# A change to a kernel

A Trainium2 kernel in raw Bass. Each change is traced through the code before it is run; then its result is given, and at the end why.

## The inputs

From the reference program:

~~~python
D_MODEL = 1024
BATCH = 1
SEQ = 256
DEPTH = 1
CONV_CH = D_MODEL
CONV_WIDTH = 31
N_HEADS = 16
HEAD_DIM = 64
ATTN_DIM = N_HEADS * HEAD_DIM
DILATION_GROUPS = ((128, 1), (512, 4), (2048, 16))
ATTN_BLOCK = 128
D_FF = 2816
FFN_CONV_WIDTH = 3
EPS = 1e-6
SPLITS = (2 * CONV_CH, 2 * CONV_CH + ATTN_DIM, 2 * CONV_CH + 2 * ATTN_DIM, 2 * CONV_CH + 3 * ATTN_DIM)
IN_COLS = 2 * CONV_CH + 3 * ATTN_DIM + 2 * D_MODEL
MLA_HEADS = 8
MLA_NOPE_DIM = 64
MLA_ROPE_DIM = 32
MLA_QK_DIM = MLA_NOPE_DIM + MLA_ROPE_DIM
MLA_V_DIM = 64
MLA_WIDTH = MLA_HEADS * MLA_V_DIM
MLA_Q_RANK = 384
MLA_KV_RANK = 256
ROPE_THETA = 10000.0
Q_BLOCK = 128
GLA_HEADS = 4
GLA_DV = D_MODEL // 2
GLA_DK = GLA_DV // 2
GLA_HEAD_K = GLA_DK // GLA_HEADS
GLA_HEAD_V = GLA_DV // GLA_HEADS
GLA_GATE_RANK = 16
GLA_GATE_TAU = 16.0
GLA_CHUNK = 64
D_FF_2 = -(-8 * D_MODEL // (3 * 256)) * 256
NORM_EPS = 1e-6
D_IN = sum(IN_SIZES)
_drawn_inputs = setup_inputs
def setup_inputs(seed=0):
    out = dict(first_inputs(seed))
    for name, value in second_inputs(seed + 1).items():
        if name != "x":
            out[name + "_2"] = value
    return out
def setup_inputs(seed=0):
    import zlib
    import numpy as np
    out = dict(_drawn_inputs(seed))
    spreads = {}
    factors = {'gate_b': 8.0,
     'conv_b': 2.963,
     'q_norm_g': 3.24,
     'k_norm_g': 2.852,
     'ffn_conv_b': 3.359,
     'ln_mix_2': 4.66,
     'mla_norm_cq_2': 8.0,
     'mla_norm_ckv_2': 8.0,
     'gla_b_gate_2': 5.179,
     'gla_norm_2': 8.0,
     'ln_ffn_2': 13.862,
     'final_norm_2': 8.072}
    for name, (base, spread) in spreads.items():
        noise = np.random.default_rng([zlib.crc32(name.encode()), seed]).standard_normal(out[name].shape)
        drawn = base * np.exp(spread * noise) if base else spread * noise
        out[name] = __import__('jax').numpy.asarray(drawn.astype(out[name].dtype))
    for name, factor in factors.items():
        out[name] = (out[name] * factor).astype(out[name].dtype)
    return out
~~~

## The kernel

This version passes the check below. Parts that the changes do not touch are left out, as marked.

~~~python
from contextlib import ExitStack
import numpy as np
import concourse.bass as bass
from concourse import mybir
F32 = mybir.dt.float32
F32R = mybir.dt.float32r
I32 = mybir.dt.int32
U32 = mybir.dt.uint32
ALU = mybir.AluOpType
ACT = mybir.ActivationFunctionType
P = 128
S = 256
D = 1024
KD = D // P
# ... lines 15 to 23 left out
NSQ = 6
# ... lines 25 to 96 left out
    for key, name, cols, kt in stream_jobs():
# ... lines 98 to 120 left out
    for key, _, cols, kt, at in placed:
# ... lines 122 to 126 left out
    for key, (kt, at, w) in where.items():
# ... lines 128 to 139 left out
def conv_plan():
# ... lines 141 to 156 left out
    for c in range(CONV_END + 1):
        quota = (2.2 if c < 12 else 3.2 if c < 24 else 2.6 if c < 34 else 3.7, 2.0 if c < 34 else 1.8)
        for n, side in enumerate((2, 1)):
# ... lines 160 to 165 left out
    for n, side in enumerate((2, 1)):
        some(n, side, 1000, CONV_END + 1)
    return beside[0], beside[1], done
NORMS = {"n1": (8, 0, 0), "cs": (8, 1, 0), "n2": (8, 0, 1), "mix": (8, 1, 0), "cq": (3, 0, 1), "ckv": (2, 1, 0),
         "ffn": (8, 0, 0), "fin": (8, 1, 1)}
# ... lines 171 to 173 left out
def norm_counts():
    steps = {"sq": lambda k, n: 4 if k == "n1" else n, "add": lambda k, n: 3 if k == "n1" else n - 2 + (k in ALL_ADDED), "sum": lambda k, n: 1, "rms": lambda k, n: 1,
             "nt": lambda k, n: n * (k not in ("cs", "fin")), "nhi": lambda k, n: n * (k not in ("cs", "fin")),
             "nlo": lambda k, n: n * (k not in ("cs", "fin")),
# ... lines 178 to 186 left out
def sq_slot(inst, i):
    return SQ_AT.get(inst, 0) + (0 if inst == "ckv" else (i - 1) % NSQ)
def nt_slot(inst, i):
    return (NT_AT.get(inst, 0) + i) % NSQ
# ... lines 191 to 204 left out
def two_blocks(nc, ws, x, vecs, pos, w_gate2, tabs, masks, out):
# ... lines 206 to 217 left out
    with ExitStack() as st:
        def sem(name):
            return st.enter_context(nc.semaphore(name))
        def sb(c, name, shape, dt=F32):
            return c.enter_context(nc.sbuf_tensor(name, shape, dt))
# ... lines 223 to 226 left out
        X = sb(st, "X", [P, KD, S])
# ... lines 228 to 233 left out
        ones = sb(st, "ones", [P, P])
        bd = sb(st, "bd", [P, P])
        ident = sb(st, "ident", [P, P])
        rst = sb(st, "rst", [P, 2, 512])
        sq = sb(st, "sq", [P, NSQ, S])
        sqa = sb(st, "sqa", [P, 2, S])
# ... lines 240 to 257 left out
        late = st.enter_context(ExitStack())
        rope = sb(late, "rope", [P, 3, S])
        wg2 = sb(late, "wg2", [80, S])
        caus = sb(late, "caus", [P, S])
        with ExitStack() as c:
            fx = sb(c, "fx", [P, FT, 2, S], F32R)
# ... lines 264 to 269 stand in the diff
            cx = sb(c, "cx", [P, 5, 2, S], F32R)
            mv = sb(c, "mv", [P, 2, 4, 2, 64])
            gv = sb(c, "gv", [P, 2, 512])
            GA2 = sb(c, "GA2", [P, KD, S])
            GB2 = sb(c, "GB2", [P, KD, S])
            gq = sb(c, "gq", [P, 2, S])
# ... lines 276 to 309 left out
        def vec(name, i=0):
            return vc[:, V[name] + i:V[name] + i + 1]
# ... lines 312 to 316 left out
        s_x = [sem(f"s_x{i}") for i in range(4)]
        s_vg, s_half = sem("s_vg"), [sem(f"s_half{i}") for i in range(HALVED)]
        s_vc, s_wg2, s_caus, s_msk, s_pos, s_out = (sem(n) for n in (
            "s_vc", "s_wg2", "s_caus", "s_msk", "s_pos", "s_out"))
        s_raw = [sem(f"s_raw{i}") for i in range(NRAW)]
        s_tb = [sem(f"s_tb{i}") for i in range(3)]
        s_hi, s_lo, s_mm = sem("s_hi"), sem("s_lo"), sem("s_mm")
        s_bank = [sem(f"s_bank{i}") for i in range(8)]
        s_con, s_cst = sem("s_con"), sem("s_cst")
        s_sq, s_add, s_sum, s_rms, s_nt, s_nhi, s_nlo = (sem(n) for n in (
            "s_sq", "s_add", "s_sum", "s_rms", "s_nt", "s_nhi", "s_nlo"))
        s_xgh, s_xgl = sem("s_xgh"), sem("s_xgl")
        s_eg, s_ci = sem("s_eg"), sem("s_ci")
        s_tapv, s_prod, s_tapg = sem("s_tapv"), sem("s_prod"), sem("s_tapg")
        s_g0 = sem("s_g0")
        s_hsq, s_hsum, s_hr, s_hsc = sem("s_hsq"), sem("s_hsum"), sem("s_hr"), sem("s_hsc")
        s_sc, s_exp, s_rec, s_nrm, s_tr, s_pv, s_ohi = (
            [sem(f"{n}{a}") for a in range(2)] for n in ("s_sc", "s_exp", "s_rec", "s_nrm", "s_tr", "s_pv", "s_ohi"))
        s_ca, s_ctanh, s_cg, s_chi, s_clo = (sem(n) for n in ("s_ca", "s_ctanh", "s_cg", "s_chi", "s_clo"))
        s_mix, s_mixh, s_mixl, s_mixv = (
            [sem(f"{n}{a}") for a in range(2)] for n in ("s_mix", "s_mixh", "s_mixl", "s_mixv"))
        s_t1, s_t2, s_row = sem("s_t1"), sem("s_t2"), sem("s_row")
        s_tanh, s_mul, s_gat, s_fhi, s_flg, s_flv = (
            [sem(f"{n}{a}") for a in range(2)] for n in ("s_tanh", "s_mul", "s_gat", "s_fhi", "s_flg", "s_flv"))
        s_rot, s_sin, s_glr, s_rk, s_dl, s_da, s_ds = (sem(n) for n in (
            "s_rot", "s_sin", "s_glr", "s_rk", "s_dl", "s_da", "s_ds"))
        s_pad = sem("s_pad")
        s_fs, s_fe, s_ql, s_pr, s_dec, s_dk, s_tk, s_cu, s_go = (sem(n) for n in (
            "s_fs", "s_fe", "s_ql", "s_pr", "s_dec", "s_dk", "s_tk", "s_cu", "s_go"))
# ... lines 346 to 351 stand in the diff
        HI = [c + 1 + min(c + 1, HALVED) for c in range(n_chunks)]
        def half(h):
            return slice(h * CW // 2, (h + 1) * CW // 2)
        def gated_half(i):
            return (s_ci, i + 1) if i < EARLY else BANK[("av", i), 0]
        ACC = {i: px[3][:, S * (n % 2):S * (n % 2) + S] for n, i in enumerate(CONV_V)}
# ... lines 358 to 368 left out
        BANK, px_of = {}, {}
        QK = [(w, i) for i in range(KD) for w in ("q", "k")]
        QKG = QK + [("g", n) for n in range(16)]
        FILL1 = attention_fills(NH + 4, range(10, 32))
        FILL2 = attention_fills(MH + 5, [[("g2", n)] for n in range(7, 16)] +
                                [[("go", i), ("go", i + 1)] for i in range(0, KD, 2)])
        SILUS = {3: (0, 1, 2), 4: (3, 4, 5), 5: (6, 7)}
# ... lines 376 to 382 stand in the diff
            return (s_row, n + 1) if f == 0 and n < 4 else BANK[keys, 0]
        def low_done(f, i):
            return (s_flg[f], i + 1) if i < FT - 2 else (s_flv[f], i - FT + 3)
        def mix_low_done(a, i):
            return (s_mixl[a], i + 1) if i < MIX_G else (s_mixv[a], i - MIX_G + 1)
        def scaled_tile(inst, i):
            return sqa[:, i - NSQ, :] if inst in SPARE and i >= NSQ else sq[:, nt_slot(inst, i), :]
        block = st.enter_context(nc.Block())
        @block.tensor
        def _(e):
            uses, turn, seen = [0] * 8, {}, [-1]
            JOBS, SMALL, VALUES, LINEAR = (0, 1, 2, 3), (4, 5, 6), (7,), (4, 5, 6, 7)
            FEW = (0, 1, 2)
            def take(key, ring):
                n = turn[ring] = turn.get(ring, -1) + 1
                b = ring[n % len(ring)]
                if uses[b]:
                    e.wait_ge(s_bank[b], uses[b])
                uses[b] += 1
                BANK[key] = (s_bank[b], uses[b])
                px_of[key] = px[b]
                return px[b]
            def job(key, xs, ready=None, rings=None):
                kt, at_, w = WHERE[key]
                rings = rings or (JOBS, JOBS)
                banks = [take((key, t), rings[t]) for t in range(1 if w == 1 else 2)]
                for k in range(kt):
# ... lines 410 to 420 left out
                    if key in WIDE:
                        b = banks[0]
                        e.matmul(b[:, :], H, both, start=first, stop=False, skip_group_check=True)
                        m = e.matmul(b[:, S:2 * S], L, xh, start=False, stop=end, skip_group_check=True)
# ... lines 425 to 429 left out
                    else:
                        for t in range(2):
                            b, ts = banks[t], slice(t * P, t * P + P)
# ... lines 433 to 437 left out
            def sums(inst, ring=SMALL):
                n, half, _ = NORMS[inst]
                b = take(("sum", inst), ring)
                e.wait_ge(s_con, 1)
                if inst == "n1":
                    e.wait_ge(s_add, 3)
                    e.matmul(b[:, 0:S], ones[:, :], sqa[:, 0, :], start=True, stop=False, skip_group_check=True)
                    e.matmul(b[:, 0:S], ones[:, :], sqa[:, 1, :], start=False, stop=True, skip_group_check=True).then_inc(
                        s_sum, 1)
                    return
                if inst in ALL_ADDED:
                    e.wait_ge(s_add, FROM["add"][inst] + n - 1)
                    e.matmul(b[:, 0:S], ones[:, :], sqa[:, half, :], start=True, stop=True, skip_group_check=True).then_inc(
                        s_sum, 1)
                    return
                e.wait_ge(s_add, FROM["add"][inst] + n - 2)
                e.matmul(b[:, 0:S], ones[:, :], sqa[:, half, :], start=True, stop=False, skip_group_check=True)
                e.wait_ge(s_sq, FROM["sq"][inst] + n)
                e.matmul(b[:, 0:S], ones[:, :], sq[:, sq_slot(inst, n - 1), :], start=False, stop=True,
                         skip_group_check=True).then_inc(s_sum, 1)
            def normed(inst):
                def ready(k):
                    e.wait_ge(s_nlo, FROM["nlo"][inst] + k + 1)
                return ready
            def scores(a, h, q_, k_):
                b = take(("sc", a, h), SMALL)
                e.matmul(b[:, 0:S], q_[:, P:S], k_[:, 0:S], start=True, stop=True, skip_group_check=True)
                e.matmul(b[:, S:S + P], q_[:, 0:P], k_[:, 0:P], start=False, stop=True, skip_group_check=True).then_inc(
                    s_sc[a], 1)
            def pair_scores(i):
                bs = [take(("sc", 0, 2 * i + par), SMALL) for par in range(2)]
                heads = [(bs[par], Q[64 * par:64 * par + 64, i, :], K[64 * par:64 * par + 64, i, :]) for par in range(2)]
                for b, q_, k_ in heads:
                    e.matmul(b[:, 0:S], q_[:, P:S], k_[:, 0:S], start=True, stop=True, skip_group_check=True)
                for b, q_, k_ in heads:
                    e.matmul(b[:, S:S + P], q_[:, 0:P], k_[:, 0:P], start=False, stop=True, skip_group_check=True).then_inc(
                        s_sc[0], 1)
            def turn_probs(a, h, sP_):
                j = h % 3
                b = take(("tr", a, h), SMALL)
# ... lines 478 to 482 left out
            def pair_values(a, i, vt, sT_):
                b = take(("pv", a, i), VALUES)
# ... lines 485 to 487 left out
                for par in range(2):
                    e.matmul(rows[par][:, 0:S], vt[:, 0, i, par, :], sT_[:, par, 0:S], start=True, stop=False,
                             skip_group_check=True)
                for par in range(2):
                    m = e.matmul(rows[par][:, P:S], vt[:, 1, i, par, :], sT_[:, par, S:384], start=False, stop=True,
                                 skip_group_check=True)
                m.then_inc(s_pv[a], 1)
            def head_sums(m):
                b = take(("hs", m), SMALL if m < 8 else VALUES if m < 15 else FEW)
# ... lines 497 to 502 left out
            for _ in range(WARM):
                e.matmul(px[VALUES[0]][:, 0:P], ones[:, :], ones[:, :], start=True, stop=True, skip_group_check=True)
# ... lines 505 to 551 left out
            def gained(inst):
                def ready(k):
                    e.wait_ge(s_xgl, FROM["xgl"][inst] + k + 1)
# ... lines 555 to 587 left out
            e.matmul(b[:, S:2 * S], wg2[64:80, P:2 * P], glr[64:80, :], start=False, stop=True,
                     skip_group_check=True).then_inc(s_dl, 1)
# ... lines 590 to 594 left out
            def products(n):
                bs = [take(("pr", n, par), LINEAR) for par in range(2)]
# ... lines 597 to 601 left out
                for i in range(4):
                    p_, t = i // 2, i % 2
                    for par in range(2):
                        o = 64 * par
                        if n == 0:
                            m = e.matmul(bs[par][:, i * P:i * P + P], gk[o:o + 64, p_, t * P:t * P + P],
                                         gq[o:o + 64, p_, t * P:t * P + P], start=(i == 0), stop=True,
                                         skip_group_check=True)
                        else:
                            m = e.matmul(bs[par][:, i * 64:i * 64 + 64], KL[n % 2][o:o + 64, p_, t * P:t * P + P],
                                         QLf[n % 2][o:o + 64, i * 64:i * 64 + 64], start=(i == 0), stop=True,
                                         skip_group_check=True)
                m.then_inc(s_pr, 1)
            def turn_keys():
                b = take("tk", LINEAR)
# ... lines 617 to 621 left out
            def chunk_sums():
                bs = [take(("cu", ci), LINEAR) for ci in range(3)]
# ... lines 624 to 626 left out
                for p_, ci in ((0, 0), (0, 1), (1, 0), (1, 1), (0, 2), (1, 2)):
                    o, t = 64 * (ci % 2), ci // 2
                    m = e.matmul(bs[ci][:, p_ * S:p_ * S + S], kd[o:o + 64, t, p_ * P:p_ * P + P],
                                 gv[o:o + 64, t, p_ * S:p_ * S + S], start=(p_ == 0), stop=True, skip_group_check=True)
                    if p_ == 1:
                        m.then_inc(s_cu, 1)
            def linear_out():
                bs = [take(("lo", par), LINEAR) for par in range(2)]
# ... lines 635 to 638 left out
                for par in range(2):
                    b = bs[par]
                    for p_ in range(2):
                        h = 2 * p_ + par
                        for t in range(2):
                            e.matmul(b[:, p_ * S + t * P:p_ * S + t * P + P], gv[:, t, h * P:h * P + P],
                                     at[:, par, (2 * p_ + t) * P:(2 * p_ + t) * P + P],
                                     start=(p_ == 0 and t == 0), stop=False, skip_group_check=True)
                for p_ in range(2):
                    for ci in range(1, 4):
                        for par in range(2):
                            o = 64 * par
                            m = e.matmul(bs[par][:, p_ * S + ci * 64:p_ * S + ci * 64 + 64], gs[o:o + 64, ci - 1, p_, :],
                                         qL[o:o + 64, p_, ci * 64:ci * 64 + 64], start=False, stop=True,
                                         skip_group_check=True)
                            if p_ == 1 and ci == 3:
                                m.then_inc(s_go, 1)
            def linear_sums():
                for pr in range(2):
                    b = take(("gs", pr), LINEAR)
                    e.wait_ge(s_gsq, 2 * pr + 2)
                    for n in range(2):
                        m = e.matmul(b[:, n * S:n * S + S], ones[:, :], sq[:, 2 * pr + n, :], start=(n == 0), stop=True,
                                     skip_group_check=True)
# ... lines 663 to 715 left out
            for i in range(KD):
                job(("mo", i), AX2, heads2_out if i == 0 else None)
            def mixed2(k):
                e.wait_ge(s_mixh[1], k + 1)
                e.wait_ge(*mix_low_done(1, k))
# ... lines 721 to 727 stand in the diff
            def half_high(n, h):
                e.wait_ge(s_raw[n] if h else s_half[n], 16)
                e.activation(whi[:, n, half(h)], raw[:, n, half(h)], ACT.Copy).then_inc(s_hi, 1)
            def highs(c):
                while made[0] <= min(c, n_chunks - 1):
# ... lines 733 to 737 left out
                    e.activation(whi[:, n % NSL, :], raw[:, n % NRAW, :], ACT.Copy).then_inc(s_hi, 1)
# ... lines 739 to 741 left out
            def square(inst, i, tile):
                n, half, _ = NORMS[inst]
                to = sqa[:, half, :] if i == 0 else sq[:, sq_slot(inst, i), :]
                if i > NSQ:
                    e.wait_ge(s_add, FROM["add"][inst] + i - NSQ)
                e.activation(to, tile, ACT.Square).then_inc(s_sq, 1)
            def rms(inst, n):
                R = rst[:, NORMS[inst][2], 0:S]
                e.wait_ge(s_sum, FROM["sum"][inst] + 1)
                e.activation(R, px_of["sum", inst][:, 0:S], ACT.Ln, bias=vec("eps"), scale=1.0 / n).then_inc(
                    BANK["sum", inst][0], 1)
                e.wait_ge(*BANK["sum", inst])
                e.activation(R, R, ACT.Exp, scale=-0.5).then_inc(s_rms, 1)
            def high_tiles(inst, n, to, behind=None):
                for i in range(n):
                    e.wait_ge(s_nt, FROM["nt"][inst] + i + 1)
                    if behind:
                        e.wait_ge(s_mm, BLOCKS[behind, i])
                    e.activation(to[:, i, 0, :], scaled_tile(inst, i), ACT.Copy).then_inc(s_nhi, 1)
            def copy_out(key, dst, scale=1.0):
                beside(key)
                e.wait_ge(s_mm, ENDS[key])
                e.activation(dst, px_of[key, 0][:, 0:S], ACT.Copy, scale=scale).then_inc(BANK[key, 0][0], 1)
            def copy_rows(key, dst):
                e.wait_ge(s_mm, ENDS[key])
                for t in range(2):
                    e.activation(dst[t], px_of[key, t][:, :], ACT.Copy).then_inc(BANK[key, t][0], 1)
# ... lines 769 to 772 left out
            for i in range(KD):
                if i % 2 == 0:
                    e.wait_ge(s_x[i // 2], 16)
                e.activation(ax[:, i, 0, :], X[:, i, :], ACT.Copy, scale=vec("norm1_g", i)).then_inc(s_xgh, 1)
# ... lines 777 to 782 left out
            e.activation(sqa[:, :, :], X[:, 0:2, :], ACT.Square).then_inc(s_sq, 1)
            for i in range(2, KD, 2):
                e.activation(sq[:, i - 2:i, :], X[:, i:i + 2, :], ACT.Square).then_inc(s_sq, 1)
            highs(3)
            rms("n1", D)
            def early_gate(i):
                e.wait_ge(*BANK[("ag", i), 0])
                e.activation(sg[:, i, :], sg[:, i, :], ACT.Tanh, scale=0.5).then_inc(s_eg, 1)
            def first_high(i):
                e.wait_ge(s_nt, i + 1)
                e.activation(hx[:, i, 0, :], sq[:, nt_slot("n1", i), :], ACT.Copy).then_inc(s_nhi, 1)
# ... lines 794 to 808 left out
            def products(c):
                for i, j in TAPS_G.get(c, ()):
                    a, w = CI[:, i, j:j + S], cw5[:, j * 8 + i:j * 8 + i + 1]
                    if j == 0:
# ... lines 813 to 815 left out
                        e.activation(CA[:, i, :], a, ACT.Identity, scale=w, bias=vec("conv_b", i)).then_inc(s_prod, 1)
                    else:
# ... lines 818 to 821 left out
                        e.activation(ct[:, j % 4, :], a, ACT.Copy, scale=w).then_inc(s_prod, 1)
            conv_squares = {}
            for n, (i, c) in enumerate(CONV_DONE[:-1]):
# ... lines 825 to 829 left out
            for i in range(EARLY, KD):
# ... lines 831 to 834 left out
                e.activation(sg[:, i % 3, :], px_of[("ag", i), 0][:, 0:S], ACT.Tanh, scale=0.5).then_inc(
# ... lines 836 to 840 left out
            for n in range(2):
# ... lines 842 to 846 left out
                for t in range(2):
                    e.activation(VT[:, t, 4 * n:4 * n + 4, :, :],
                                 px_of[("v", n), t][:, :].rearrange("p (a e w) -> p a e w", a=4, e=2),
                                 ACT.Copy).then_inc(BANK[("v", n), t][0], 1)
            e.preload_act_table_set(LOG)
            def gate(n):
# ... lines 853 to 855 left out
                e.activation(G[:, n % 8, :], px_of[("g", n), 0][:, 0:S], ACT.Tanh, scale=0.5, bias=hb[:, n:n + 1]).then_inc(
                    BANK[("g", n), 0][0], 1)
            def first_gate():
                e.wait_ge(*BANK[("g", 0), 0])
                e.wait_ge(s_cst, 1)
                e.activation(GA[:, 0, :], GA[:, 0, :], ACT.Tanh, scale=0.5, bias=hb[:, 0:1]).then_inc(s_g0, 1)
            def qkg(m):
# ... lines 863 to 866 left out
                if 0 <= m - 2 < 16:
                    h, R = m - 2, rst[:, m % 2, 0:S]
# ... lines 869 to 871 left out
                    e.activation(R, px_of["hs", h][:, 0:S], ACT.Ln, bias=vec("eps"), scale=1.0 / 64).then_inc(
                        BANK["hs", h][0], 1)
                    e.wait_ge(*BANK["hs", h])
                    e.activation(R, R, ACT.Exp, scale=-0.5).then_inc(s_hr, 1)
# ... lines 876 to 878 left out
                if w in "qk":
# ... lines 880 to 882 left out
                    e.activation(hsq[:, m % 3, :], px_of[(w, i), 0][:, 0:S], ACT.Square).then_inc(s_hsq, 1)
                    e.activation((Q if w == "q" else K)[:, i, :], px_of[(w, i), 0][:, 0:S], ACT.Copy).then_inc(
# ... lines 885 to 887 left out
                else:
                    e.wait_ge(s_mm, ENDS["g", 0])
                    e.activation(GA[:, 0, :], px_of[("g", 0), 0][:, 0:S], ACT.Copy).then_inc(BANK[("g", 0), 0][0], 1)
            for m in range(10):
                qkg(m)
            def exps(a, h, sS_, sP_, mx_):
# ... lines 894 to 897 left out
                e.activation(sP_[:, j, 0:S], sS_[:, j, 0:S], ACT.Exp, scale=-1.0, bias=mx_[:, h, 2:3],
                             accum_out=mx_[:, h, 4:5])
                e.activation(sP_[:, j, S:384], sS_[:, j, S:384], ACT.Exp, scale=-1.0, bias=mx_[:, h, 3:4],
                             accum_out=mx_[:, h, 5:6]).then_inc(s_exp[a], 1)
            def probs_out(a, h, sT_):
# ... lines 903 to 905 left out
                e.activation(sT_[:, h % 2, :], px_of["tr", a, h][:, 0:384], ACT.Copy).then_inc(BANK["tr", a, h][0], 1)
            def values_high(a, i, to):
                e.wait_ge(s_pv[a], i + 1)
                e.activation(to[:, i, 0, :], px_of["pv", a, i][:, 0:S], ACT.Copy).then_inc(s_ohi[a], 1)
# ... lines 910 to 920 left out
            def conv_high(i):
                e.wait_ge(s_cg, i + 1)
                e.wait_ge(s_mm, ENDS["g", 15])
                e.activation(hx[:, i, 0, :], CA[:, i, :], ACT.Copy, scale=vec("conv_norm_g", i)).then_inc(s_chi, 1)
            for i in range(KD):
# ... lines 926 to 932 left out
                elif i == 2:
# ... lines 934 to 936 left out
                    rms("cs", D)
                for n in SILUS.get(i - 1, ()):
                    conv_high(n)
                for n in SILUS.get(i, ()):
# ... lines 941 to 944 left out
                    e.activation(sg[:, n % 3, :], CA[:, n, :], ACT.Tanh, scale=cg5[:, n:n + 1]).then_inc(s_ctanh, 1)
            def split_high(a, i, G, to, after):
                e.wait_ge(s_mix[a], i + 1)
                e.wait_ge(s_mm, after)
                e.activation(to, G[:, i, :], ACT.Copy).then_inc(s_mixh[a], 1)
            for i in range(KD):
                beside(("co", i))
                split_high(0, i, GA, ax[:, i, 0, :], ENDS["ao", 7])
            def residual(key, i, inst, g, free):
# ... lines 954 to 959 stand in the diff
                    e.activation(hx[:, i, 0, :], X[:, i, :], ACT.Copy, scale=vec(g, i)).then_inc(s_xgh, 1)
                square(inst, i, X[:, i, :])
                if not g:
                    e.activation(X[:, i, :], X[:, i, :], ACT.Copy, scale=vec("final_norm_2", i)).then_inc(s_og, 1)
            for i in range(KD):
# ... lines 965 to 971 left out
            def ffn(f):
                kg, ku, kdn, inst, g, before, after, g_after = FFNS[f]
                keys = [(k, i) for i in range(FT) for k in (kg, ku)]
                def row(n):
# ... lines 976 to 981 left out
                    if f == 0:
# ... lines 983 to 988 left out
                        e.activation(buf, b[:, 0:S], ACT.Identity, scale=vec("ffn_conv_w", 88 + r),
                                     bias=vec("ffn_conv_b", r)).then_inc(s_t1, 1)
                    elif n >= 4:
                        e.wait_ge(s_mm, ENDS[keys[n]])
                        e.activation(buf, px_of[keys[n], 0][:, 0:S], ACT.Copy).then_inc(s_t1, 1)
                def tanh(i):
# ... lines 995 to 997 left out
                    e.activation(tt[:, i % NB, :], ug[:, i % NB, :], ACT.Tanh, scale=0.5).then_inc(s_tanh[f], 1)
                def high(i):
                    e.wait_ge(s_gat[f], i + 1)
                    e.activation(fx[:, i, 0, :], tt[:, i % NB, :], ACT.Copy).then_inc(s_fhi[f], 1)
                for n in range(4):
                    beside(keys[n])
                    if n == 0:
                        rms(inst, D)
# ... lines 1006 to 1035 left out
            for n, key in enumerate((("cq", 0), ("cq", 1), ("cq", 2), ("ckv", 0))):
                beside(key)
                if n == 0:
                    rms("mix", D)
            high_tiles("mix", KD, hx, ("ckv", 0))
            for n in range(3):
                e.wait_ge(*BANK[("cq", n), 0])
                if n == 1:
                    e.wait_ge(s_nlo, FROM["nlo"]["cq"])
# ... lines 1045 to 1052 left out
            e.activation(glr[64:80, :], px_of[("kr", 0), 0][64:80, 0:S], ACT.Copy).then_inc(s_glr, 1)
            rms("cq", 3 * P)
# ... lines 1055 to 1060 left out
            rms("ckv", 2 * P)
            e.wait_ge(s_da, 1)
            e.activation(ge, ge, ACT.Exp, scale=-1.0).then_inc(s_da, 1)
            e.wait_ge(s_da, 2)
            e.activation(ge, ge, ACT.Ln, bias=vec("one")).then_inc(s_da, 1)
# ... lines 1066 to 1073 left out
            def factors(n):
                E = eb[:, n % 2, :]
                e.wait_ge(s_fs, n)
                e.activation(E, E, ACT.Exp, scale=1.0 / 16).then_inc(s_fe, 1)
            def decays():
                e.wait_ge(s_fs, 7)
                e.activation(eb[:, 1, :], eb[:, 1, :], ACT.Exp, scale=-1.0 / 16).then_inc(s_dec, 1)
                e.wait_ge(s_ql, 6)
                e.activation(eb[:, 0, :], bcf, ACT.Exp, scale=1.0 / 16).then_inc(s_dec, 1)
                e.activation(ebl[:, :, :].rearrange("p a c -> p (a c)"), last64.rearrange("p n w -> p (n w)"), ACT.Exp,
                             scale=1.0 / 16).then_inc(s_dec, 1)
            def linear(key):
# ... lines 1086 to 1092 left out
                elif n == 7:
                    e.wait_ge(s_tk, 1)
                    e.activation(kd[:, :, :].rearrange("p a s -> p (a s)"), px_of["tk"][:, :], ACT.Copy).then_inc(
                        BANK["tk"][0], 1)
                elif n == 10:
                    for par in range(2):
                        e.wait_ge(s_go, par + 1)
                        e.activation(go[:, par, :], px_of["lo", par][:, 0:S], ACT.Copy)
                        e.activation(go[:, 2 + par, :], px_of["lo", par][:, S:2 * S], ACT.Copy).then_inc(
                            BANK["lo", par][0], 1)
                elif n == 11:
                    for h in range(4):
                        e.wait_ge(*BANK["lo", h % 2])
                        e.activation(sq[:, h, :], go[:, h, :], ACT.Square).then_inc(s_gsq, 1)
                elif n == 12:
                    e.preload_act_table_set(LOG)
                    for pr in range(2):
                        R = rst[:, pr, :]
                        e.wait_ge(s_gsm, pr + 1)
                        e.activation(R, px_of["gs", pr][:, :], ACT.Ln, bias=vec("eps"), scale=1.0 / P).then_inc(
                            BANK["gs", pr][0], 1)
                        e.wait_ge(*BANK["gs", pr])
                        e.activation(R, R, ACT.Exp, scale=-0.5).then_inc(s_gr, 1)
                elif n == 15:
                    e.wait_ge(s_mm, ENDS["mv", 0])
                    for h in range(4):
                        e.wait_ge(s_gg, h + 1)
                        e.activation(cx[:, h, 0, :], go[:, h, :], ACT.Copy).then_inc(s_gph, 1)
# ... lines 1121 to 1124 left out
            for i in range(4):
                beside(("kn", i))
                e.wait_ge(s_mm, ENDS["kn", i])
                e.activation(KH[0:64, i, 0, :], px_of[("kn", i), 0][0:64, 0:S], ACT.Copy)
                e.activation(KH[64:P, i, 1, :], px_of[("kn", i), 0][64:P, 0:S], ACT.Copy).then_inc(BANK[("kn", i), 0][0], 1)
# ... lines 1130 to 1132 left out
            for t in range(2):
                e.activation(mv[:, t, :, :, :], px_of[("mv", 0), t][:, :].rearrange("p (a e w) -> p a e w", a=4, e=2),
                             ACT.Copy).then_inc(BANK[("mv", 0), t][0], 1)
            linear(("mv", 0))
            for i in range(4):
                beside(("og", i))
                e.wait_ge(s_mm, ENDS["og", i])
                e.activation(og[:, i, :], px_of[("og", i), 0][:, 0:S], ACT.Tanh, scale=0.5).then_inc(s_ogt, 1)
                linear(("og", i))
            def late(key):
                beside(key)
                if key[0] == "g2":
# ... lines 1145 to 1147 left out
                    e.activation(G[:, n % 8, :], px_of[key, 0][:, 0:S], ACT.Tanh, scale=0.5).then_inc(BANK[key, 0][0], 1)
# ... lines 1149 to 1160 left out
                    e.wait_ge(s_dk, 2)
                if 0 <= n - 4 < MH:
                    probs_out(1, n - 4, sT2)
            for i in range(KD):
                beside(("mo", i))
                split_high(1, i, GA2, MX[i][0], ENDS["go", 7])
# ... lines 1167 to 1175 stand in the diff
            def half_low(n, h):
                e.wait_ge(s_hi, 2 * n + h + 1)
                e.tensor_tensor(wlo[:, n, half(h)], raw[:, n, half(h)], whi[:, n, half(h)], ALU.subtract).then_inc(s_lo, 1)
            def lows(c):
                while made[0] <= c:
                    n = made[0]
# ... lines 1182 to 1190 left out
            def scaled(inst, i, src, g):
                e.wait_ge(s_rms, FROM["rms"][inst] + 1)
                if i >= NSQ and inst not in SPARE:
                    e.wait_ge(s_nlo, FROM["nlo"][inst] + i - NSQ + 1)
                e.scalar_tensor_tensor(out=scaled_tile(inst, i), in0=src, scalar=vec(g, i),
                                       in1=rst[:, NORMS[inst][2], 0:S], op0=ALU.mult, op1=ALU.mult).then_inc(s_nt, 1)
            def low_tile(inst, i, to):
                e.wait_ge(s_nhi, FROM["nhi"][inst] + i + 1)
                e.tensor_tensor(to[:, i, 1, :], scaled_tile(inst, i), to[:, i, 0, :], ALU.subtract).then_inc(s_nlo, 1)
            def add_square(inst, i):
                e.wait_ge(s_sq, FROM["sq"][inst] + i + 1)
                if i > 1:
                    e.wait_ge(s_add, FROM["add"][inst] + i - 1)
                acc = sqa[:, NORMS[inst][1], :]
                e.tensor_tensor(acc, acc, sq[:, sq_slot(inst, i), :], ALU.add).then_inc(s_add, 1)
# ... lines 1206 to 1213 left out
            for i in range(KD):
                e.wait_ge(s_xgh, i + 1)
                e.scalar_tensor_tensor(out=ax[:, i, 1, :], in0=X[:, i, :], scalar=vec("norm1_g", i), in1=ax[:, i, 0, :],
# ... lines 1217 to 1223 left out
            for i in range(3):
                e.wait_ge(s_sq, i + 2)
                if i:
                    e.wait_ge(s_add, i)
                e.tensor_tensor(sqa[:, :, :], sqa[:, :, :], sq[:, 2 * i:2 * i + 2, :], ALU.add).then_inc(s_add, 1)
            lows(3)
            def early(key, to):
                e.wait_ge(s_mm, ENDS[key])
                e.tensor_tensor(to, px_of[key, 0][:, 0:S], rst[:, 0, 0:S], ALU.mult).then_inc(BANK[key, 0][0], 1)
# ... lines 1233 to 1237 left out
            def first_tiles(scales, low_parts):
                for i in scales:
                    scaled("n1", i, X[:, i, :], "norm1_g")
                for i in low_parts:
                    low_tile("n1", i, hx)
            e.wait_ge(s_rms, 1)
# ... lines 1244 to 1263 left out
            e.tensor_scalar(qg8[:, :], vec("qg"), -0.125, None, ALU.mult).then_inc(s_cst, 1)
            early(("av", 2), CI[:, 2, 30:])
            early_gated(2)
            def taps(c):
                for i, j in TAPS_V.get(c, ()):
                    a, w = CI[:, i, j:j + S], cw5[:, j * 8 + i:j * 8 + i + 1]
                    if j == 0:
# ... lines 1271 to 1275 left out
                        e.tensor_scalar(ACC[i], a, w, vec("conv_b", i), ALU.mult, ALU.add).then_inc(s_tapv, 1)
# ... lines 1277 to 1293 left out
            def qkg(m, i=None):
# ... lines 1295 to 1300 left out
                if 0 <= m - 3 < 16:
                    w, i = QK[m - 3]
                    R = rst[:, (m - 3) % 2, 0:S]
                    e.wait_ge(s_hr, m - 2)
                    e.wait_ge(s_cst, 4)
                    if w == "k":
                        e.scalar_tensor_tensor(out=K[:, i, :], in0=K[:, i, :], scalar=vec("kg"), in1=R, op0=ALU.mult,
                                               op1=ALU.mult).then_inc(s_hsc, 1)
                    else:
                        e.scalar_tensor_tensor(out=Q[:, i, :], in0=Q[:, i, :], scalar=qg8[:, 0:1], in1=R, op0=ALU.mult,
# ... lines 1311 to 1344 left out
            def conv_low(i):
                e.wait_ge(s_chi, i + 1)
                e.scalar_tensor_tensor(out=hx[:, i, 1, :], in0=CA[:, i, :], scalar=vec("conv_norm_g", i),
# ... lines 1348 to 1393 left out
            def residual(key, i, inst, g, free):
                beside(key)
                if g and i:
                    low_gained(i - 1, inst, g, free)
                e.wait_ge(s_mm, ENDS[key])
                if key in WIDE:
                    e.scalar_tensor_tensor(out=X[:, i, :], in0=px_of[key, 0][:, S:2 * S], scalar=0.5, in1=X[:, i, :],
# ... lines 1401 to 1406 stand in the diff
                    low_gained(i, inst, g, free)
                    add_square(inst, i)
            def low_gained(i, inst, g, free):
                e.wait_ge(s_xgh, FROM["xgh"][inst] + i + 1)
                e.wait_ge(s_mm, free)
                e.scalar_tensor_tensor(out=hx[:, i, 1, :], in0=X[:, i, :], scalar=vec(g, i), in1=hx[:, i, 0, :],
# ... lines 1413 to 1415 left out
            def rotary(n):
# ... lines 1417 to 1422 left out
                elif n == 1:
                    e.tensor_scalar(ang, r0, vec("inv"), None, ALU.mult).then_inc(s_rot, 1)
# ... lines 1425 to 1431 left out
                elif n == 7:
                    e.tensor_scalar(kf, ang, vec("over"), -TWO_PI, ALU.is_gt, ALU.mult).then_inc(s_rot, 1)
                elif n == 8:
                    e.scalar_tensor_tensor(out=r1, in0=kf, scalar=vec("shift"), in1=ang, op0=ALU.add,
# ... lines 1436 to 1438 left out
                else:
                    e.wait_ge(s_sin, 1)
                    e.tensor_scalar(rope[:, 0, :], rope[:, 0, :], vec("sgn"), None, ALU.mult).then_inc(s_rot, 1)
# ... lines 1442 to 1445 left out
            def ffn(f):
                kg, ku, kdn, inst, g, before, after, g_after = FFNS[f]
                keys = [(k, i) for i in range(FT) for k in (kg, ku)]
                R = rst[:, NORMS[inst][2], 0:S]
                def plain(n):
# ... lines 1451 to 1453 left out
                    e.wait_ge(s_rms, FROM["rms"][inst] + 1)
                    e.tensor_tensor(z, px_of[keys[n], 0][:, 0:S], R, ALU.mult).then_inc(BANK[keys[n], 0][0], 1)
                def row(n):
# ... lines 1457 to 1467 left out
                    e.scalar_tensor_tensor(out=buf[:, 1:S], in0=b[:, 0:S - 1], scalar=vec("ffn_conv_w", 44 + r),
                                           in1=buf[:, 1:S], op0=ALU.mult, op1=ALU.add).then_inc(s_t2, 1)
                    e.wait_ge(s_t2, n + 1)
                    e.scalar_tensor_tensor(out=buf[:, 2:S], in0=b[:, 0:S - 2], scalar=vec("ffn_conv_w", r),
# ... lines 1472 to 1481 left out
                for n in range(2):
                    beside(keys[n])
                    for i in (range(4), range(4, KD))[n]:
                        scaled(inst, i, X[:, i, :], g)
# ... lines 1486 to 1515 left out
            def latent(n, key):
                e.wait_ge(s_mm, ENDS[key])
                e.tensor_tensor(cc[:, n, :], px_of[key, 0][:, 0:S], rst[:, 0, 0:S], ALU.mult).then_inc(BANK[key, 0][0], 1)
            FIRST = (("cq", 0), ("cq", 1), ("cq", 2), ("ckv", 0))
            for n, key in enumerate(FIRST[:3]):
                beside(key)
                if n == 0:
                    for i in range(4):
                        scaled("mix", i, X[:, i, :], "ln_mix_2")
                    latent(0, key)
                elif n == 1:
                    for i in range(4, NSQ):
# ... lines 1528 to 1557 left out
            e.tensor_copy(KH[0:64, :, 1, :], turned[0:64].to_broadcast([64, 4, S])).then_inc(BANK["rk"][0], 1)
# ... lines 1559 to 1592 left out
            def level_add(n):
                e.wait_ge(s_pr, n + 1)
                if n == 0:
                    e.wait_ge(s_msk, 16)
                    mb = msk[:, 0:P].rearrange("p (a i) -> p a i", a=1).to_broadcast([P, 4, P])
# ... lines 1598 to 1601 left out
                else:
                    s = LEVELS[n]
                    mb = msk[:, P + 64 * (n - 1):P + 64 * n].bitcast(U32).rearrange("p (a n w) -> p a n w", a=1, w=s)
                    for par in range(2):
                        e.wait_ge(*BANK["pr", n - 1, par])
                        to = at[:, par, :].rearrange("p (a n w) -> p a n w", a=4, w=2 * s)[:, :, :, s:2 * s]
                        e.copy_predicated(to, mb.to_broadcast([P, 4, 64 // s, s]),
                                          px_of["pr", n, par][:, 0:S].rearrange("p (a n w) -> p a n w", a=4, w=s)).then_inc(
                                              BANK["pr", n, par][0], 1)
            def linear(key):
# ... lines 1612 to 1616 left out
                elif n == 6:
                    e.tensor_tensor(eb[:, 1, :].rearrange("p (n w) -> p n w", w=64), bv64,
                                    last64.to_broadcast([P, 8, 64]), ALU.subtract).then_inc(s_fs, 1)
# ... lines 1620 to 1630 left out
                elif n == 9:
                    e.wait_ge(s_dec, 3)
                    for ci in range(3):
# ... lines 1634 to 1636 left out
                        for p_ in range(2):
                            for hf in range(2):
                                r = slice(64 * hf, 64 * hf + 64)
# ... lines 1640 to 1647 left out
                elif n in (13, 14):
                    pr = n - 13
                    e.wait_ge(s_gr, pr + 1)
                    for k in range(2):
                        h = 2 * pr + k
                        e.scalar_tensor_tensor(out=go[:, h, :], in0=go[:, h, :], scalar=vec("gla_norm_2"),
                                               in1=rst[:, pr, k * S:k * S + S], op0=ALU.mult, op1=ALU.mult).then_inc(s_gn, 1)
# ... lines 1655 to 1707 left out
                mix(1, ("mo", i), i, GA2, GB2, ("go", i))
                if i > MIX_G:
                    mix_low(1, i - 1, GA2, MX[i - 1][1], MX[i - 1][0])
            mix_low(1, KD - 1, GA2, MX[KD - 1][1], MX[KD - 1][0])
            beside(("mo", KD - 1))
# ... lines 1713 to 1726 stand in the diff
                if 0 < i < NORMS[inst][0] - 1:
                    acc = sqa[:, NORMS[inst][1], :]
                    e.wait_ge(s_sq, FROM["sq"][inst] + i + 1)
                    if i > 1:
                        e.wait_ge(s_add, FROM["add"][inst] + i - 1)
                    e.tensor_tensor(acc, acc, sq[:, sq_slot(inst, i), :], ALU.add).then_inc(s_add, 1)
            e.memset(ones[:, :], 1.0).then_inc(s_con, 1)
# ... lines 1734 to 1752 left out
            for n, (i, c) in enumerate(CONV_DONE[:-1]):
# ... lines 1754 to 1776 left out
            for i in range(1, KD):
                for n in SILUS.get(i, ()):
                    e.wait_ge(s_rms, FROM["rms"]["cs"] + 1)
                    e.tensor_tensor(CA[:, n, :], CA[:, n, :], rst[:, 0, 0:S], ALU.mult).then_inc(s_ca, 1)
# ... lines 1781 to 1834 left out
        def _(e):
# ... lines 1836 to 1848 left out
            def tiles(i):
                e.dma_start(X[:, 2 * i:2 * i + 2, :], xv[i]).then_inc(s_x[i], 16)
# ... lines 1851 to 1861 left out
            loads(ahead(last_chunk(QKG[9])) + NRAW)
            for h in range(3):
                table(h)
            for n in range(NH + 4):
                if 3 <= n + 2 < NH:
                    table(n + 2)
# ... lines 1868 to 1878 stand in the diff
    d = P + p - np.arange(S)[None, :]
    count = ((d >= 0) & (d <= 128)).astype(np.float64) + ((d >= 0) & (d % 4 == 0)) + ((d >= 0) & (d % 16 == 0))
    lc = np.where(count > 0, np.log(np.maximum(count, 1)), NEG)
    tabs = np.empty((NH + 1, P, S), np.float32)
    for h in range(NH):
        slope = 2.0 ** (-8.0 * (h + 1) / NH)
        tabs[h] = -np.where(count > 0, lc - slope * d, NEG)
    tabs[NH] = -np.where(d >= 0, 0.0, NEG)
    j, i = np.arange(P)[:, None], np.arange(P)[None, :]
    ms = [(j == i).astype(np.float32)]
    for s in LEVELS[1:]:
        m = (j // (2 * s) == i // (2 * s)) & (j % (2 * s) < s)
        ms.append(m[:, i[0] % (2 * s) >= s].astype(np.float32))
    ms = np.concatenate(ms, 1)
    half = np.arange(16, dtype=np.float32) / np.float32(16)
    inv = (np.float32(1.0) / (np.float32(10000.0) ** half)).astype(np.float32)
    q = np.arange(P)
    cosine = q % 64 < 32
    sgn = np.where(~cosine & (q % 32 < 16), -1.0, 1.0).astype(np.float32)
    over, shift = (np.where(cosine, np.pi / 2, v).astype(np.float32) for v in (100.0, 0.0))
    return tabs, ms, inv[q % 16], sgn, over, shift
def kernel(**inputs):
    import concourse.bacc as bacc
    from concourse.bass_utils import run_bass_kernel_spmd
    a = {k: np.ascontiguousarray(v) for k, v in inputs.items()}
    placed, n_chunks = place_jobs()
    ws = np.zeros((n_chunks, P, CW), np.float32)
# ... lines 1906 to 1914 left out
    vecs = np.zeros((P, NV), np.float32)
    def put(name, rows):
        vecs[:, V[name]:V[name] + rows.shape[0]] = rows.T
    for name in ("norm1_g", "gate_b", "conv_b", "conv_norm_g", "norm2_g", "ffn_conv_b", "ln_mix_2", "mla_norm_cq_2",
                 "mla_norm_ckv_2", "gla_b_gate_2", "gla_norm_2", "ln_ffn_2", "final_norm_2", "conv_w", "ffn_conv_w"):
        put(name, a[name].reshape(-1, P))
    put("qg", np.concatenate([a["q_norm_g"][0]] * 2)[None])
    put("kg", np.concatenate([a["k_norm_g"][0]] * 2)[None])
# ... lines 1923 to 1926 left out
    put("eps", np.full((1, P), EPS, np.float32))
    put("one", np.ones((1, P), np.float32))
    put("sel", np.tile(np.eye(32, dtype=np.float32), (4, 4)))
    xs = np.ascontiguousarray(a["x"][0].T.reshape(KD // 2, 2, P, S).transpose(0, 2, 1, 3).reshape(KD // 2 * P, 2 * S))
    feed = {
        "ws": ws, "xs": xs, "vecs": vecs,
        "pos": np.ascontiguousarray(np.broadcast_to(a["positions_2"].reshape(1, S), (P, S))),
        "wgate": a["gla_w_gate2_2"][0], "tabs": tabs, "lmask": ms,
    }
    nc = bacc.Bacc("TRN2", target_bir_lowering=False, num_devices=1)
    args = [nc.dram_tensor(n, v.shape, mybir.dt.from_np(v.dtype), kind="ExternalInput").ap() for n, v in feed.items()]
    out = nc.dram_tensor("out", (P, KD * S), F32, kind="ExternalOutput").ap()
# ... lines 1939 to 1942 stand in the diff
~~~

## The check

Each version is built for the chip and then run in the instruction-level simulator with its race detector on. The run must end, and the outputs must be finite and agree with the reference within bounds. A version can fail by a data race, a semaphore race, a deadlock, NaN or inf, wrong values, a read of memory that it has not written, or a refusal by the build. The simulator fills memory that was never written with NaN and refuses most reads of bytes that still belong to an earlier tile. The race detector takes semaphore waits and drains, with what follows from them, as order. Queue order serves between TensorE's matmuls and transposes, except in the row-tile case below; on another engine it does not order a compute instruction's write after an earlier compute instruction's read, whatever the distance. It also counts as data races, when nothing orders them, two engines on one PSUM bank and 32-partition quadrant, reads included; two matmuls from different row tiles of one tiling mode into one bank and quadrant; and two Pool instructions in which different Q7 cores both read or both write the same 16 partitions, the cores being counted from each operand's start partition. A wait on an engine's compute instruction covers its earlier compute instructions. Most reads of SBUF or PSUM bytes last written under another tensor's name are refused, padding included.

## Change 1, to the kernel above

~~~diff
--- before.py
+++ after.py
@@ -264,6 +264,7 @@
             ug = sb(c, "ug", [P, NB, S])
             uv = sb(c, "uv", [P, NB, S])
             tt = sb(c, "tt", [P, NB, S])
+            Y = sb(c, "Y", [P, 2, KD, P])
         with ExitStack() as c:
             KH = sb(c, "KH", [P, 4, 2, S])
             cc = sb(c, "cc", [P, 5, S])
@@ -346,6 +347,7 @@
         s_gsq, s_gsm, s_gr, s_ogt, s_gn, s_gg, s_gph, s_gpv, s_gpg = (sem(n) for n in (
             "s_gsq", "s_gsm", "s_gr", "s_ogt", "s_gn", "s_gg", "s_gph", "s_gpv", "s_gpg"))
         s_cor = sem("s_cor")
+        s_fx, s_fq, s_fm, s_fr = (sem(n) for n in ("s_fx", "s_fq", "s_fm", "s_fr"))
         s_og, s_ov = sem("s_og"), sem("s_ov")
         FROM = norm_counts()
         LOW = {c: (s_lo, c + 1 + min(c + 1, HALVED)) for c in range(n_chunks)}
@@ -376,7 +378,9 @@
         FFNS = [("ug", "uv", "dn", "n2", "norm2_g", ("wo", 7), "mix", "ln_mix_2"),
                 ("fg", "fu", "fd", "ffn", "ln_ffn_2", ("wo2", 7), "fin", None)]
         xv = [x[i * P:(i + 1) * P, :].rearrange("p (k s) -> p k s", k=2) for i in range(KD // 2)]
-        outv = out.rearrange("p (k s) -> p k s", k=KD)
+        outv = out.rearrange("p (h k s) -> p h k s", h=2, k=KD)
+        def tokens(h):
+            return slice(h * P, h * P + P)
         posi = ug[:, 4, :].bitcast(I32)
         def row_done(f, n):
             keys = FFNS[f][n % 2], n // 2
@@ -721,7 +725,14 @@
             for i in range(KD):
                 job(("wo2", i), MX, mixed2 if i == 0 else None)
             ffn(1)
-            sums("fin")
+            bs = [take(("fin", h), SMALL) for h in range(2)]
+            e.wait_ge(s_add, FROM["add"]["fin"] + KD - 2)
+            for h in range(2):
+                e.matmul(bs[h][:, 0:P], ones[:, :], sqa[:, 1, tokens(h)], start=True, stop=False, skip_group_check=True)
+            for h in range(2):
+                e.wait_ge(s_fq, h + 1)
+                e.matmul(bs[h][:, 0:P], ones[:, :], sq[:, sq_slot("fin", KD - 1), tokens(h)], start=False, stop=True,
+                         skip_group_check=True).then_inc(s_fm, 1)
         @block.scalar
         def _(e):
             made = [HALVED]
@@ -954,6 +965,8 @@
                 beside(key)
                 if i == KD - 2:
                     e.preload_act_table_set(LOG)
+                if not g and i == KD - 1:
+                    return
                 e.wait_ge(*BANK[key, 0])
                 if g:
                     e.wait_ge(s_mm, free)
@@ -1167,9 +1180,20 @@
             for i in range(KD):
                 residual(("wo2", i), i, "ffn", "ln_ffn_2", ENDS["g2", 15])
             ffn(1)
-            rms("fin", D)
-            e.wait_ge(s_ov, KD // 2 + 1)
-            e.dma_start(outv[:, KD - 1, :], X[:, KD - 1, :]).then_inc(s_out, 16)
+            for h in range(2):
+                e.wait_ge(s_fx, h + 1)
+                e.activation(sq[:, sq_slot("fin", KD - 1), tokens(h)], X[:, KD - 1, tokens(h)], ACT.Square).then_inc(s_fq, 1)
+            for h in range(2):
+                R = rst[:, 1, tokens(h)]
+                e.wait_ge(s_fm, h + 1)
+                e.activation(R, px_of["fin", h][:, 0:P], ACT.Ln, bias=vec("eps"), scale=1.0 / D).then_inc(BANK["fin", h][0], 1)
+                e.wait_ge(*BANK["fin", h])
+                e.activation(R, R, ACT.Exp, scale=-0.5).then_inc(s_fr, 1)
+                if h == 0:
+                    e.activation(X[:, KD - 1, :], X[:, KD - 1, :], ACT.Copy, scale=vec("final_norm_2", KD - 1)).then_inc(
+                        s_og, 1)
+            e.wait_ge(s_ov, 5)
+            e.dma_start(outv[:, 1, KD - 2:, :], Y[:, 1, KD - 2:, :]).then_inc(s_out, 16)
         @block.vector
         def _(e):
             made = [HALVED]
@@ -1401,6 +1425,11 @@
                                            op0=ALU.mult, op1=ALU.add).then_inc(s_cor, 1)
                     corrected[0] += 1
                     e.wait_ge(s_cor, corrected[0])
+                if not g and i == KD - 1:
+                    for h in range(2):
+                        e.scalar_tensor_tensor(out=X[:, i, tokens(h)], in0=px_of[key, 0][:, tokens(h)], scalar=0.5,
+                                               in1=X[:, i, tokens(h)], op0=ALU.mult, op1=ALU.add).then_inc(s_fx, 1)
+                    return
                 e.scalar_tensor_tensor(out=X[:, i, :], in0=px_of[key, 0][:, 0:S], scalar=0.5, in1=X[:, i, :], op0=ALU.mult,
                                        op1=ALU.add).then_inc(BANK[key, 0][0], 1)
                 if g and i == KD - 1:
@@ -1713,14 +1742,12 @@
             for i in range(KD):
                 residual(("wo2", i), i, "ffn", "ln_ffn_2", ENDS["g2", 15])
             ffn(1)
-            e.wait_ge(s_rms, FROM["rms"]["fin"] + 1)
-            R = rst[:, 1:2, 0:S].to_broadcast([P, 2, S])
-            for i in range(0, KD - 2, 2):
-                e.wait_ge(s_og, i + 2)
-                e.tensor_tensor(X[:, i:i + 2, :], X[:, i:i + 2, :], R, ALU.mult).then_inc(s_ov, 1)
-            for i in (KD - 2, KD - 1):
-                e.wait_ge(s_og, i + 1)
-                e.tensor_tensor(X[:, i, :], X[:, i, :], rst[:, 1, 0:S], ALU.mult).then_inc(s_ov, 1)
+            for h, parts in enumerate(((0, 6, KD), (0, 4, 6, KD))):
+                e.wait_ge(s_fr, h + 1)
+                for i, j in zip(parts, parts[1:]):
+                    e.wait_ge(s_og, j)
+                    e.tensor_tensor(Y[:, h, i:j, :], X[:, i:j, tokens(h)],
+                                    rst[:, 1:2, tokens(h)].to_broadcast([P, j - i, P]), ALU.mult).then_inc(s_ov, 1)
         @block.gpsimd
         def _(e):
             def add_square(inst, i):
@@ -1868,11 +1895,9 @@
                 for m in FILL1[n]:
                     loads(ahead(last_chunk(QKG[m])) + NRAW)
             loads(n_chunks)
-            for i in range(0, KD - 2, 2):
-                e.wait_ge(s_ov, i // 2 + 1)
-                e.dma_start(outv[:, i:i + 2, :], X[:, i:i + 2, :]).then_inc(s_out, 16)
-            e.wait_ge(s_ov, KD // 2)
-            e.dma_start(outv[:, KD - 2, :], X[:, KD - 2, :]).then_inc(s_out, 16)
+            for n, (h, i, j) in enumerate(((0, 0, 6), (0, 6, KD), (1, 0, 4), (1, 4, 6))):
+                e.wait_ge(s_ov, n + 1)
+                e.dma_start(outv[:, h, i:j, :], Y[:, h, i:j, :]).then_inc(s_out, 16)
             e.wait_ge(s_out, 80)
 def shape_constants():
     p = np.arange(P)[:, None]
@@ -1939,4 +1964,4 @@
     two_blocks(nc, args[0], args[1], args[2], args[3], args[4], args[5], args[6], out)
     r = run_bass_kernel_spmd(nc, [feed], core_ids=[0])
     y = r.results[0]["out"]
-    return np.ascontiguousarray(y.reshape(P, KD, S).transpose(2, 1, 0).reshape(1, S, D))
+    return np.ascontiguousarray(y.reshape(P, 2, KD, P).transpose(1, 3, 2, 0).reshape(1, S, D))
~~~

### Trace

1. Hunks in order.
- H1: new SBUF tensor `Y` [P, 2, KD, P] fp32, in the scope of `fx`, `ug`, `uv`, `tt`.
- H2: semaphores `s_fx`, `s_fq`, `s_fm`, `s_fr`.
- H3: `outv` becomes `p h k s`; `tokens(h)` is columns 128h..128h+128.
- H4 (TensorE): `sums("fin")` is replaced by two banks `("fin", h)` from `SMALL` and four matmuls on `sqa[:, 1]` and `sq`; waits on `s_add`, `s_fq`; increments `s_fm`.
- H5 (ScalarE `residual`): early return for `not g`, i = 7.
- H6 (ScalarE tail): two Squares, Ln/Exp per half into `rst[:, 1]`, in-place scale of `X[:, 7, :]`, DMA from `Y`.
- H7 (VectorE `residual`): i = 7 in two halves, incrementing `s_fx`.
- H8 (VectorE tail): five multiplies into `Y`, on `s_fr`, `s_og`, `s_ov`.
- H9 (Sync): four DMAs from `Y`.
- H10: host reshape.

2. `Y`, space and name. It takes 2·8·128·4 = 8192 bytes per partition. Most allocations are left out, so no total can be formed. `Y` is allocated after `tt` inside a scope that closes, and the next scope (`KH`, `cc`, `cx`, `mv`, `gv`, `GA2`, ...) opens at the same point, so those tensors can lie on the same bytes. Every `Y` read follows a `Y` write (step 6), so the name rule holds. Are the writes ordered after the last use of the aliased tensors? They wait on `s_fr`, which follows `s_fm`, `s_fq`, `s_fx` and `e.wait_ge(s_mm, ENDS[key])` for the last down projection of `ffn(1)`. That projection descends from the `wo2` jobs, which waited in `mixed2` on the mixing results. The chain covers the printed uses.

3. H7 on VectorE. For i = 7 the WIDE branch, if taken, ends in `e.wait_ge(s_cor, corrected[0])`, so the halves see the corrected `X`. Half 0 writes `X[:, 7, 0:128]` and brings `s_fx` to 1; half 1 writes `X[:, 7, 128:256]` and brings it to 2. The increment of `BANK[key, 0][0]` is gone. Does a later `take` wait on that bank? The remaining takes use `SMALL` = (4, 5, 6); jobs default to `JOBS` = (0, 1, 2, 3). The old ScalarE wait `e.wait_ge(*BANK[key, 0])` is skipped by H5. Whether `ffn` passes a ring is left out; on the printed default nothing waits for the missing increment.

4. H5, what leaves with the return: the `BANK` wait, `square("fin", 7, ...)` with its `e.wait_ge(s_add, FROM["add"]["fin"] + 1)` (i = 7 > NSQ = 6), and the eighth `s_og`. `sq_slot("fin", 7)` has (7−1) % 6 = 0, the slot of i = 1, last read by the add for i = 1. Is the new Square's overwrite still after that read? The GpSimd `add_square` handles 0 < i < 7; its callers are left out. The new Square waits only on `s_fx`, from VectorE. Whether ScalarE already knows `s_add` ≥ FROM + 1 through another wait lies in the unseen `ffn` lines. This is a possible write-after-read, undecided on the page. `s_sq` and `s_rms` end one lower; "fin" is the last norm and the old waiters are removed.

5. H4 and H6, counts. TensorE waits `s_add` ≥ FROM + 6, the same n − 2 as in `sums`. Each bank gets a `start=True` matmul of [128, 128], then an accumulate after `s_fq` ≥ h+1. Two consecutive turns of a ring of three give different banks, so one group's start clears no bits of the other. `s_fm` goes 1, 2. Ln h reads bank h after `s_fm` ≥ h+1 while TensorE may write only the other bank. Ln then Exp on `R` is separated by `e.wait_ge(*BANK["fin", h])`, as in `rms`. `R` is `rst[:, 1, 0:128]` or `rst[:, 1, 128:256]`, inside the `rst[:, 1, 0:S]` of the old code. No wait cycle appears: `s_fx` → `s_fq` → `s_fm` → `s_fr` and `s_og` = 8 → `s_ov`.

6. H8, H9 and the ScalarE DMA. h = 0: parts (0,6), (6,8), waits `s_og` ≥ 6, 8; `s_ov` = 1, 2. h = 1: (0,4), (4,6), (6,8); `s_ov` = 3, 4, 5. `s_og` gets seven increments from i = 0..6 and the eighth from H6. Sync waits 1..4 for (0,0:6), (0,6:8), (1,0:4), (1,4:6); ScalarE waits 5 for (1,6:8). Five DMAs of 16 give the 80 in `e.wait_ge(s_out, 80)`. Operands are all fp32 SBUF from partition 0, shapes [P, j−i, 128]. The host takes (p, h, k, s) to (h, s, k, p): token 128h + s, feature 128k + p, matching the layout of `X`.

7. ScalarE tail in order:
- A: Square reads `X[:, 7, 0:128]`, `s_fq` = 1.
- B: Square reads `X[:, 7, 128:256]`, `s_fq` = 2.
- wait `s_fm` ≥ 1; C: Ln, increments the bank semaphore.
- wait on C; D: Exp, `s_fr` = 1.
- E: `e.activation(X[:, KD - 1, :], X[:, KD - 1, :], ACT.Copy, scale=...)` writes all 256 columns.

Is the write E ordered after the read B? Queue order does not serve on ScalarE. `s_fm` ≥ 1 follows only `s_fq` ≥ 1, which covers A and not B. The second wait, `e.wait_ge(*BANK["fin", 0])`, is a wait on C, a ScalarE compute instruction, and a wait on an engine's compute instruction covers its earlier compute instructions. B precedes C, so B is complete before D and E issue. That line closes it. E's read of half 1 follows VectorE's write through `e.wait_ge(s_fx, 2)` before B.

8. Step 4 again, against printed lines. A writes `sq[:, slot, 0:128]` and B writes columns 128:256. The add for i = 1 read the full slot as `sq[:, sq_slot(inst, i), :]`. The old code carried an explicit wait for exactly this: `if i > NSQ: e.wait_ge(s_add, FROM["add"][inst] + i - NSQ)`, that is FROM + 1. What does A inherit? On ScalarE, the squares for i = 1..6 have i ≤ NSQ and wait on no `s_add` of "fin". Through `s_fx`, VectorE's `residual` calls `add_square` only under `if g and i == KD - 1`, and `g` is None for "fin", so the adds for i = 1..6 belong to the GpSimd helper with `0 < i < NORMS[inst][0] - 1`. VectorE's printed waits before `s_fx` are `s_mm` and `s_cor`. TensorE's wait on `s_add` for "fin" comes after `ffn(1)`, so after the `s_mm` increment that VectorE waits on, and it reaches ScalarE only through `s_fm`, after A and B. Earlier waits on `s_add` are for lower counts of earlier norms. The `beside` helpers deal with weight chunks and their bodies are left out; the last down job has no printed reason to wait on GpSimd's "fin" adds. No printed line orders the GpSimd read of the slot before A's write, so the doubt of step 4 stands as a fault.

9. The in-place scale of step 7 is closed by the bank wait, the counts agree, and no deadlock shows. The one open fault is the dropped `s_add` wait: ScalarE's Square overwrites the `sq` slot of i = 1 with nothing ordering it after GpSimd's add that read it. In time the add is long finished, so values would be right, but the detector goes by waits. Space for `Y` is a lesser, unsummed risk. The forecast is a data race on `sq`.

Verdict before the run: it fails with a data race (chance of passing: 17 in 100).

### Result

The version failed with a data race.

~~~text
RaceCondition: Single-core race (core 0)
WRITE(sq) without proper synchronization with prior op READ(sq) which is Pool instruction #241, but this WRITE is only synchronized with Pool instructions through #240.
Prior Instruction I-12547 :  PL TensorTensor wait:S[s_sq]>=43 out=[dt.float32@sqa_set+256:[[512, 128], [1, 256]]] in=[dt.float32@sqa_set+256:[[512, 128], [1, 256]], dt.float32@sq_set:[[1536, 128], [1, 256]]] op=AluOpType.add  update:S[s_add]++1
Current Instruction I-9172 : ACT Activation wait:S[s_fx]>=1 out=[dt.float32@sq_set:[[1536, 128], [1, 128]]] in=[dt.float32@X_set+1792:[[2048, 128], [1, 128]], 0, 1, 0] func=ActivationFunctionType.Square  update:S[s_fq]++1
~~~

## Trying a fix

Steps 4 and 8 found this: the write is the first-half ScalarE Square waiting on `s_fx` >= 1, the read Pool #241, the add for i = 1, synchronized only through #240. A repair can wait on `s_add` for that add before both Squares, as `square` did.

~~~diff
--- before.py
+++ after.py
@@ -1181,4 +1181,5 @@
                 residual(("wo2", i), i, "ffn", "ln_ffn_2", ENDS["g2", 15])
             ffn(1)
+            e.wait_ge(s_add, FROM["add"]["fin"] + KD - 1 - NSQ)
             for h in range(2):
                 e.wait_ge(s_fx, h + 1)
~~~

KD - 1 - NSQ is 1, so the wait is the one that `square` made for i = 7, and both halves stand behind it. The add needs only squares issued earlier on ScalarE, so no cycle appears. The remaining risk is a fault that the race hid: the missing bank increment of the last down job if its left-out call passes a ring that meets `SMALL`, or the bytes under `Y`. The printed lines point to neither. Chance of passing: 84 in 100.

The patched version passed the check.

The run confirms that the added wait clears the race and that no second fault shows in the check; the patched version was not run on a chip. It cures the fault and restores the dropped order, giving up only the freedom of the two Squares to start before that add. The forecast's "needs only squares issued earlier on ScalarE" rests partly on the left-out callers of GpSimd's `add_square`.

## Why change 1 failed

In the passing kernel `square` protected the slot with `if i > NSQ: e.wait_ge(s_add, FROM["add"][inst] + i - NSQ)`. The rule comes from the check as stated: semaphore waits, drains and what follows from them order a write after another engine's read.

The Trainium skill, "Trainium Architecture — The Big Picture", states that engines run independently and that unsynchronised access to the same memory is a real hazard. A late add on a chip could sum some or all of tile 7's squares in place of tile 1's (not run).

The trace in hindsight. The verdict and the forecast of a data race on `sq` were right. Steps 4 and 8 decided the case, and both hold.

Step 8 rested on left-out lines (the callers of GpSimd's `add_square`, the `ffn` and `beside` bodies); the message confirms the pair of instructions. Steps 2 and 3 also rested on unseen lines, and step 9's "the add is long finished" is a guess, not run. The patched version differs from the failing one by one wait, so space for `Y`, its aliasing, the missing bank increment and the in-place scale of step 7 all pass the check.

To carry over. When an early return or an inlined rewrite bypasses a helper that writes a reused slot, list the waits inside the helper and check that each earlier read of the slot that they guarded is still ordered before the new write, by the same wait or by another order that the check accepts.
